# A change to a kernel

A Trainium2 kernel in Tile. Each change is traced through the code before it is run; then its result is given, and at the end why.

## The inputs

From the reference program:

~~~python
D_MODEL = 2048
BATCH = 1
SEQ = 256
DEPTH = 1
D_MIX = D_MODEL
D_FOX = D_MIX // 2
D_HGRN = D_MIX - D_FOX
FOX_HEADS = 8
FOX_HEAD_DIM = D_FOX // FOX_HEADS
HGRN_EXPAND = 128
HGRN_HEADS = D_HGRN // HGRN_EXPAND
HGRN_DV = D_HGRN // HGRN_HEADS
D_FF = 5632
CONV_WIDTH = 3
PLE_DIM = 256
Q_BLOCK = 128
CHUNK = 64
EPS = 1e-6
OFF_FOX_K = D_FOX
OFF_FOX_V = 2 * D_FOX
OFF_FOX_F = 3 * D_FOX
OFF_HG_Q = OFF_FOX_F + FOX_HEADS
OFF_HG_F = OFF_HG_Q + D_HGRN
OFF_HG_I = OFF_HG_F + D_HGRN
OFF_HG_G = OFF_HG_I + D_HGRN
N_IN = OFF_HG_G + D_HGRN
kernel_name = 'fox_hgrn2_parallel_hybrid_block'
_drawn_inputs = setup_inputs
def setup_inputs(seed: int = 0) -> dict:
    key = jax.random.key(seed)
    ks = jax.random.split(key, 20)
    f32 = jnp.float32
    def nrm(k, shape, fan_in):
        return jax.random.normal(k, shape, f32) * fan_in ** -0.5
    def gain(k, shape):
        return 1.0 + 0.01 * jax.random.normal(k, shape, f32)
    return {
        'x': jax.random.normal(ks[0], (BATCH, SEQ, D_MODEL), f32),
        'p': jax.random.normal(ks[1], (DEPTH, BATCH, SEQ, PLE_DIM), f32),
        'g_mix_pre': gain(ks[2], (DEPTH, D_MODEL)),
        'w_in': nrm(ks[3], (DEPTH, D_MODEL, N_IN), D_MODEL),
        'b_fox_f': jax.random.uniform(ks[4], (DEPTH, FOX_HEADS), f32, minval=1.0, maxval=4.0),
        'w_hgrn_lb': 0.1 * jax.random.normal(ks[5], (DEPTH, D_HGRN), f32),
        'g_hgrn_out': gain(ks[6], (DEPTH, HGRN_DV)),
        'w_out': nrm(ks[7], (DEPTH, D_MIX, D_MODEL), D_MIX),
        'g_mix_post': gain(ks[8], (DEPTH, D_MODEL)),
        'g_ffn_pre': gain(ks[9], (DEPTH, D_MODEL)),
        'w_up': nrm(ks[10], (DEPTH, D_MODEL, 2 * D_FF), D_MODEL),
        'conv_w': nrm(ks[11], (DEPTH, CONV_WIDTH, 2 * D_FF), CONV_WIDTH),
        'conv_b': 0.01 * jax.random.normal(ks[12], (DEPTH, 2 * D_FF), f32),
        'w_down': nrm(ks[13], (DEPTH, D_FF, D_MODEL), D_FF),
        'g_ffn_post': gain(ks[14], (DEPTH, D_MODEL)),
        'g_ple_in': gain(ks[15], (DEPTH, D_MODEL)),
        'w_ple_gate': nrm(ks[16], (DEPTH, D_MODEL, D_MODEL), D_MODEL),
        'w_ple_proj': nrm(ks[17], (DEPTH, PLE_DIM, D_MODEL), PLE_DIM),
        'g_ple_post': gain(ks[18], (DEPTH, D_MODEL)),
    }
def setup_inputs(seed=0):
    import zlib
    import numpy as np
    out = dict(_drawn_inputs(seed))
    spreads = {}
    factors = {'g_mix_pre': 3.495,
     'g_hgrn_out': 34.377,
     'g_mix_post': 35.768,
     'g_ffn_pre': 40.4,
     'conv_b': 41.867,
     'g_ffn_post': 184.293,
     'g_ple_in': 175.018,
     'g_ple_post': 200.0}
    for name, (base, spread) in spreads.items():
        noise = np.random.default_rng([zlib.crc32(name.encode()), seed]).standard_normal(out[name].shape)
        drawn = base * np.exp(spread * noise) if base else spread * noise
        out[name] = __import__('jax').numpy.asarray(drawn.astype(out[name].dtype))
    for name, factor in factors.items():
        out[name] = (out[name] * factor).astype(out[name].dtype)
    return out
~~~

## The kernel

This version passes the check below.

~~~python
import numpy as np
from contextlib import ExitStack
import concourse.bass as bass
import concourse.tile as tile
from concourse import mybir
from concourse._compat import with_exitstack
F32 = mybir.dt.float32
F32R = mybir.dt.float32r
I8 = mybir.dt.int8
AF = mybir.ActivationFunctionType
ALU = mybir.AluOpType
AX = mybir.AxisListType
P = 128
S = 256
D = 2048
KT = D // P
NH = 8
FF = 5632
NF = FF // P
PLE = 256
EPS = 1e-6
OFF_K = 1024
OFF_V = 2048
OFF_HQ = 3080
OFF_HF = 4104
OFF_HI = 5128
WPIECE = 1032
LEVELS = (1, 2, 4, 8, 16, 32, 64)
@with_exitstack
def block_kernel(ctx, tc, a, out):
    nc = tc.nc
    x_d = a["x"]
    w_in = a["w_in"][0]
    const = ctx.enter_context(tc.tile_pool(name="const", bufs=1))
    wp = ctx.enter_context(tc.tile_pool(name="wp", bufs=1))
    big = ctx.enter_context(tc.tile_pool(name="big", bufs=1))
    acc_p = ctx.enter_context(tc.tile_pool(name="acc", bufs=4, space=bass.MemoryType.PSUM))
    aux_p = ctx.enter_context(tc.tile_pool(name="aux", bufs=4, space=bass.MemoryType.PSUM))
    vT = const.tile([P, 57], F32, name="vT")
    nc.scalar.dma_start(vT, a["vec"])
    nc.scalar.preload_act_table_set("natural_log_exp_and_others")
    cnt = [0]
    def nm(s):
        cnt[0] += 1
        return f"{s}_{cnt[0]}"
    def acc():
        return acc_p.tile([P, 512], F32, tag="acc", name=nm("acc"))
    def aux():
        return aux_p.tile([P, 512], F32, tag="aux", name=nm("aux"))
    def f32(t):
        return t.bitcast(F32)
    def piece(src, parts=1, pool=None, bufs=3, before=None, into=None):
        k, w = src.shape[1:]
        n = k * w
        raw = wp.tile([P, WPIECE], F32, tag="raw", name=nm("raw"), bufs=4)
        pool = pool or wp
        hi, lo = into or (pool.tile([P, WPIECE], F32R, tag=h, name=nm(h), bufs=bufs) for h in ("hi", "lo"))
        for i in range(parts):
            r = slice(i * n // parts, (i + 1) * n // parts)
            ks = slice(i * k // parts, (i + 1) * k // parts)
            if before:
                before(i)
            nc.sync.dma_start(raw[:, r].rearrange("p (k c) -> p k c", c=w), src[:, ks, :])
            nc.scalar.copy(hi[:, r], raw[:, r])
            nc.vector.tensor_sub(lo[:, r], raw[:, r], f32(hi[:, r]))
        return tuple(t[:, :n].rearrange("p (k c) -> p k c", c=w) for t in (hi, lo))
    def load_late(dst, src):
        tc.keep_in_program_order(nc.sync.dma_start(dst, src))
    def mm3(ps, l, r, first, last):
        nc.tensor.matmul(ps, l[0], r[0], start=first, stop=False)
        nc.tensor.matmul(ps, l[0], r[1], start=False, stop=False)
        nc.tensor.matmul(ps, l[1], r[0], start=False, stop=last)
    def joined(dst, ps, pool, scale=None, bufs=1):
        t = pool.tile([P, S], F32, tag="half", name=nm("half"), bufs=bufs)
        nc.scalar.activation(t, ps[:, S:], AF.Copy, scale=1.0 if scale is None else scale)
        if scale is None:
            nc.vector.tensor_add(dst, ps[:, :S], t)
        else:
            nc.vector.scalar_tensor_tensor(dst, ps[:, :S], scale, t, ALU.mult, ALU.add)
    def k_tiles(w, k0, n, cols):
        return w[k0 * P : (k0 + n) * P, cols].rearrange("(k p) c -> p k c", p=P)
    def feat_tiles(w, col, act_t, pump=None, parts=1, first=None, alloc=None, nt=2):
        ps = [(alloc or acc)() for _ in range(nt)]
        g = 8 // nt
        for kk in range(KT // g):
            before = (lambda i: first(kk, i)) if first else None
            hi, lo = piece(k_tiles(w, kk * g, g, slice(col, col + nt * P)), parts, before=before)
            for k in range(g):
                kt = kk * g + k
                for n in range(nt):
                    f = slice(n * P, (n + 1) * P)
                    both = (ps[n], hi[:, k, f], act_t[2][:, kt, :])
                    cross = (ps[n][:, :S], lo[:, k, f], act_t[0][:, kt, :])
                    for o, l, r in (both, cross) if kt == 0 else (cross, both):
                        wide = r.shape[-1] > S
                        nc.tensor.matmul(o, l, r, start=kt == 0 and wide, stop=kt == KT - 1 and wide)
            if pump:
                pump()
        return ps
    def tok_chunk(w, col, act_t, kts, pump=None, lag=0, width=512, **kw):
        ps = [acc()[:, :width] for _ in range(2)]
        g = 1024 // width
        n = len(kts) // g
        pieces = []
        def part(i, t):
            tt = slice(t * P, (t + 1) * P)
            hi, lo = pieces[i]
            for k in range(g):
                kt = kts[g * i] + k
                mm3(
                    ps[t],
                    (act_t[0][:, kt, tt], act_t[1][:, kt, tt]),
                    (hi[:, k, :], lo[:, k, :]),
                    i == 0 and k == 0,
                    i == n - 1 and k == g - 1,
                )
        for i in range(n + lag):
            if i < n:
                pieces.append(piece(k_tiles(w, kts[g * i], g, slice(col, col + width)), **kw))
                part(i, 0)
            if i >= lag:
                part(i - lag, 1)
            if pump:
                pump()
        return ps
    ident = const.tile([P, P], F32, name="ident")
    nc.gpsimd.memset(ident, 0.0)
    nc.gpsimd.affine_select(
        out=ident, in_=ident, compare_op=ALU.not_equal, fill=1.0, base=0, pattern=[[-1, P]], channel_multiplier=1
    )
    ones = const.tile([P, 256], F32, name="ones")
    nc.gpsimd.memset(ones, 1.0)
    warm = aux()
    for _ in range(4):
        nc.tensor.matmul(warm[:, :S], ones[:, :P], ones, start=True, stop=True)
    mhalf = const.tile([P, 4], F32, name="mhalf")
    nc.gpsimd.memset(mhalf, -0.5)
    def rstd_of(dst, ss, n, width):
        nc.gpsimd.tensor_scalar(dst, ss, 1.0 / width, EPS, ALU.mult, ALU.add)
        nc.gpsimd.tensor_tensor(dst, dst, mhalf[:, :n], ALU.pow)
    def rstd_rows(dst, rstd):
        dg = const.tile([P, S], F32, tag="diag", name=nm("diag"))
        for t in range(2):
            nc.vector.tensor_scalar(dg[:, t * P : (t + 1) * P], ident, rstd[:, t : t + 1], None, ALU.mult)
        ps = aux()
        nc.tensor.matmul(ps[:, :S], ones[:, :P], dg, start=True, stop=True)
        nc.scalar.copy(dst, ps[:, :S])
    junk = const.tile([P, 512], F32, name="junk")
    g_mix, g_ffn, g_ple = (vT[:, i * KT : (i + 1) * KT] for i in range(3))
    g_o = vT[:, 56:57]
    def split_tile(name):
        parts = [big.tile([P, n, 2 * S], F32R, tag=tag, name=f"{name}_{tag}") for n, tag in ((12, "A"), (4, "B"))]
        class View:
            def __init__(self, c0, c1):
                self.cols = slice(c0, c1)
            def __getitem__(self, at):
                p, kt, c = at
                return parts[kt // 12][p, kt % 12, self.cols][:, c]
        return View(0, S), View(S, 2 * S), View(0, 2 * S)
    xT = split_tile("xT")
    rbc = const.tile([P, S], F32, tag="rbc", name="rbc_x")
    rst = const.tile([P, 2], F32, tag="rst", name="rst_x")
    def split_from(ps, g, hi, lo):
        nc.scalar.activation(hi, ps, AF.Copy, scale=g)
        nc.vector.scalar_tensor_tensor(lo, ps, g, f32(hi), ALU.mult, ALU.subtract)
    def rows_to_t(rows, k0, g, dst):
        for kt in (k0, k0 + 1):
            ps = aux()
            for t in range(2):
                nc.tensor.transpose(ps[:, t * P : (t + 1) * P], rows[:, t, kt * P : (kt + 1) * P], ident)
            split_from(ps[:, :S], g[:, kt : kt + 1], dst[0][:, kt, :], dst[1][:, kt, :])
    def sum_sq(dst, src):
        return nc.scalar.activation(junk[:, : src.free_size()], src, AF.Square, accum_out=dst)
    yp = ctx.enter_context(ExitStack())
    yT_pool = yp.enter_context(tc.tile_pool(name="yT", bufs=1))
    yT = tuple(yT_pool.tile([P, KT, S], F32R, name=n) for n in ("yT_hi", "yT_lo"))
    p1 = ctx.enter_context(ExitStack())
    pp = p1.enter_context(tc.tile_pool(name="p1", bufs=1))
    def scr(shape=None, name="s"):
        n = 512 if shape is None else int(np.prod(shape))
        t = pp.tile([P, 512], F32, tag="scr", name=nm(name), bufs=6)[:, :n]
        if shape is not None and len(shape) == 2:
            t = t.rearrange("p (a b) -> p a b", a=shape[0])
        return t
    def load_xt(ci, i):
        kt = ci * 2 + i
        x_ = scr((S,), name="xt")
        nc.sync.dma_start(x_, a["xT"][kt * P : (kt + 1) * P, :])
        split_from(x_, g_mix[:, kt : kt + 1], xT[0][:, kt, :], xT[1][:, kt, :])
    ssx = const.tile([P, 2, 4], F32, name="ssx")
    xrow = [pp.tile([P, 2, 1024], F32, tag=t, name=f"x_{t}") for t in ("v_h", "v_f")]
    def load_x(ci, i):
        t, c = divmod(ci, 4)
        x_ = xrow[t].rearrange("p a b -> p (a b)")[:, c * 512 : (c + 1) * 512]
        nc.sync.dma_start(x_, x_d[t * P : (t + 1) * P, c * 512 : (c + 1) * 512])
        sum_sq(ssx[:, t, c : c + 1], x_)
    def stats_x():
        sst = const.tile([P, 2], F32, tag="sst", name="sst_x")
        nc.vector.tensor_reduce(sst, ssx, axis=AX.X, op=ALU.add)
        rstd_of(rst, sst, 2, D)
        rstd_rows(rbc, rst)
    rst_x = rst
    masks = pp.tile([P, 1024], I8, name="masks")
    dmask = masks[:, 768:]
    keep = pp.tile([P, 512], F32, name="keep")
    nc.gpsimd.memset(keep, 1.0)
    nc.gpsimd.memset(keep.rearrange("p (n c) -> p n c", c=64)[:, :, 0:1], 0.0)
    tri = pp.tile([P, P], F32, name="tri")
    nc.gpsimd.affine_select(
        out=tri, in_=ones[:, :P], compare_op=ALU.is_ge, fill=0.0, base=0, pattern=[[1, P]], channel_multiplier=-1
    )
    lb = pp.tile([P, NH], F32, name="lb")
    oml = pp.tile([P, NH], F32, name="oml")
    wl = vT[:, 48:56]
    lbt = pp.tile([P, 3, NH], F32, name="lbt")
    nc.vector.tensor_sub(lbt[:, 0, :], wl, wl)
    nc.scalar.activation(lbt[:, 0, :], lbt[:, 0, :], AF.Exp)
    nc.vector.reciprocal(lbt[:, 1, :], lbt[:, 0, :])
    nc.vector.tensor_mul(lbt[:, 2, :], lbt[:, 0, :], lbt[:, 1, :])
    nc.vector.tensor_sub(lb, lbt[:, 2, :], lbt[:, 2, :])
    nc.vector.tensor_scalar(oml, lb, -1.0, 1.0, ALU.mult, ALU.add)
    sc = [pp.tile([P, 4, P], F32, name=f"sc{i}") for i in range(4)]
    for i in range(4):
        nc.gpsimd.memset(sc[i], 0.0)
    chk = [pp.tile([P, 4, 64], F32, name=f"chk{i}") for i in range(2)]
    for i in range(2):
        nc.gpsimd.memset(chk[i], 0.0)
    off = [pp.tile([P, 2, P], F32, name=f"off{i}") for i in range(4)]
    cb = pp.tile([P, NH, 3, P], F32, name="cb")
    c_tok = pp.tile([P, 2, NH], F32, name="c_tok")
    bfb = pp.tile([P, NH], F32, name="bfb")
    def pair_tile(tag, name, bufs):
        return pp.tile([P, 2, S], F32, tag=tag, name=nm(name), bufs=bufs)
    side = []
    quota = [0.0, 1.2]
    def pump():
        quota[0] += quota[1]
        n = int(quota[0])
        quota[0] -= n
        while n and side:
            try:
                next(side[0])
                n -= 1
            except StopIteration:
                side.pop(0)
    def log_sigmoid(dst, f, n):
        na = scr((n,), "na")
        nc.vector.scalar_tensor_tensor(na, f, -1.0, f, ALU.mult, ALU.min)
        nc.scalar.activation(na, na, AF.Exp)
        ln = scr((n,), "ln")
        nc.scalar.activation(ln, na, AF.Ln, bias=ones[:, 0:1])
        nc.vector.scalar_tensor_tensor(dst, f, 0.0, ln, ALU.min, ALU.subtract)
        return ln
    def hgrn_scores(pr, F, Q):
        fl = lambda t: t.rearrange("p h t -> p (h t)")
        Ff = fl(F)
        ls = scr(name="ls")
        L = log_sigmoid(ls, Ff, 512)
        xm = scr(name="xm")
        nc.vector.tensor_scalar(xm, Ff, -43.0, None, ALU.max)
        nc.scalar.activation(xm, xm, AF.Exp, scale=-1.0)
        yield
        for h in range(2):
            hs = slice(h * S, (h + 1) * S)
            nc.scalar.activation(
                xm[:, hs], xm[:, hs], AF.Ln, bias=ones[:, 0:1], scale=lb[:, 2 * pr + h : 2 * pr + h + 1]
            )
        nc.vector.tensor_add(ls, ls, xm)
        K = pair_tile("K", "K", 3)
        kx = scr(name="kx")
        nc.vector.scalar_tensor_tensor(kx, Ff, 0.0, L, ALU.max, ALU.add)
        nc.scalar.activation(fl(K), kx, AF.Exp, scale=-1.0)
        yield
        for h in range(2):
            nc.vector.tensor_scalar(K[:, h, :], K[:, h, :], oml[:, 2 * pr + h : 2 * pr + h + 1], None, ALU.mult)
        cum = pair_tile("cum", "cum", 3)
        nc.vector.tensor_tensor_scan(fl(cum), keep, ls, 0.0, ALU.mult, ALU.add)
        yield
        scf = sc[pr]
        ch = chk[pr % 2]
        chunks = [(2 * h + b, h, b * P, o) for h in range(2) for b in range(2) for o in (0, 64)]
        ps = aux()
        for i, h, b, o in chunks:
            ts = slice(b + o, b + o + 64)
            nc.tensor.matmul(ps[o : o + 64, i * 64 : (i + 1) * 64], K[:, h, ts], Q[:, h, ts], start=True, stop=True)
        nc.vector.copy_predicated(ch.rearrange("p a t -> p (a t)"), dmask, ps[:, :256])
        yield
        half = lambda t, B: fl(t).rearrange("p (n w b) -> p n w b", w=2, b=B)
        D64 = None
        for li, B in enumerate(LEVELS):
            nn = 512 // (2 * B)
            c4 = half(cum, B)
            Dt = scr(name="D")
            D4 = Dt.rearrange("p (n w b) -> p n w b", w=2, b=B)
            W = pair_tile("W", "W", 2)
            W4 = half(W, B)
            QK = pair_tile("QK", "QK", 2)
            QK4 = half(QK, B)
            if B < 64:
                r = c4[:, :, 0, B - 1 : B].to_broadcast([P, nn, 2 * B])
                nc.vector.tensor_sub(
                    Dt.rearrange("p (n c) -> p n c", c=2 * B), fl(cum).rearrange("p (n c) -> p n c", c=2 * B), r
                )
                nc.scalar.activation(W4[:, :, 1, :], D4[:, :, 1, :], AF.Exp)
            else:
                r = c4[:, :, 0, B - 1 : B].to_broadcast([P, nn, B])
                nc.vector.tensor_sub(D4[:, :, 0, :], c4[:, :, 0, :], r)
                nc.scalar.activation(W4[:, :, 1, :], c4[:, :, 1, :], AF.Exp)
                D64 = Dt
            nc.scalar.activation(W4[:, :, 0, :], D4[:, :, 0, :], AF.Exp, scale=-1.0)
            nc.vector.tensor_mul(QK4[:, :, 1, :], W4[:, :, 1, :], half(Q, B)[:, :, 1, :])
            nc.vector.tensor_mul(QK4[:, :, 0, :], W4[:, :, 0, :], half(K, B)[:, :, 0, :])
            yield
            ps = aux()
            if B < 64:
                for i, h, b, o in chunks:
                    blk = QK[:, h, b + o : b + o + 64]
                    nc.tensor.matmul(
                        ps[o : o + 64, i * 32 : (i + 1) * 32],
                        blk,
                        blk.rearrange("p (n w b) -> p n w b", w=2, b=B)[:, :, 1, :],
                        start=True,
                        stop=True,
                    )
                nc.vector.copy_predicated(
                    ch.rearrange("p a t -> p (a t)").rearrange("p (n w b) -> p n w b", w=2, b=B)[:, :, 1, :],
                    masks[:, li * P : (li + 1) * P].rearrange("p (n b) -> p n b", b=B),
                    ps[:, :P].rearrange("p (n b) -> p n b", b=B),
                )
            else:
                for o in (0, 64):
                    nc.gpsimd.tensor_copy(scf[o : o + 64, :, o : o + 64], ch[o : o + 64, :, :])
                for i in range(4):
                    blk = QK[:, i // 2, (i % 2) * P : (i % 2 + 1) * P]
                    nc.tensor.matmul(ps[:64, i * 64 : (i + 1) * 64], blk[:, :64], blk[:, 64:], start=True, stop=True)
                nc.scalar.copy(scf[:64, :, 64:], ps[:64, :256].rearrange("p (i t) -> p i t", i=4))
            yield
        c4 = cum.rearrange("p h (c t) -> p h c t", t=64)
        D4 = D64.rearrange("p (h c t) -> p h c t", h=2, t=64)
        Dt = scr(name="D128")
        E4 = Dt.rearrange("p (h c t) -> p h c t", h=2, t=64)
        l1 = c4[:, :, 1, 63:64].to_broadcast([P, 2, 64])
        l2 = c4[:, :, 2, 63:64].to_broadcast([P, 2, 64])
        nc.vector.tensor_sub(E4[:, :, 0, :], D4[:, :, 0, :], l1)
        nc.vector.tensor_sub(E4[:, :, 1, :], c4[:, :, 1, :], l1)
        nc.vector.tensor_add(E4[:, :, 3, :], c4[:, :, 3, :], l2)
        W = pair_tile("W", "W", 2)
        W4 = W.rearrange("p h (c t) -> p h c t", t=64)
        QK = pair_tile("QK", "QK", 2)
        E3 = Dt.rearrange("p (h t) -> p h t", h=2)
        nc.scalar.activation(W[:, :, :P], E3[:, :, :P], AF.Exp, scale=-1.0)
        nc.scalar.activation(W4[:, :, 2, :], c4[:, :, 2, :], AF.Exp)
        nc.scalar.activation(W4[:, :, 3, :], E4[:, :, 3, :], AF.Exp)
        nc.vector.tensor_mul(QK[:, :, :P], W[:, :, :P], K[:, :, :P])
        nc.vector.tensor_mul(QK[:, :, P:], W[:, :, P:], Q[:, :, P:])
        yield
        ps = aux()
        for h in range(2):
            nc.tensor.matmul(ps[:, h * P : (h + 1) * P], QK[:, h, :P], QK[:, h, P:], start=True, stop=True)
        nc.scalar.copy(off[pr].rearrange("p h t -> p (h t)"), ps[:, :256])
        yield
    def hgrn_out(pr, sg):
        ps = aux()
        for h in range(2):
            fs = slice((2 * pr + h) * P, (2 * pr + h + 1) * P)
            o0 = ps[:, 2 * h * P : (2 * h + 1) * P]
            o1 = ps[:, (2 * h + 1) * P : (2 * h + 2) * P]
            nc.tensor.matmul(o0, sc[pr][:, 2 * h, :], v_h[:, 0, fs], start=True, stop=True)
            nc.tensor.matmul(o1, off[pr][:, h, :], v_h[:, 0, fs], start=True, stop=False)
            nc.tensor.matmul(o1, sc[pr][:, 2 * h + 1, :], v_h[:, 1, fs], start=False, stop=True)
        so = pp.tile([P, 4], F32, tag="so", name=nm("so"), bufs=2)
        for i in range(4):
            sum_sq(so[:, i : i + 1], ps[:, i * P : (i + 1) * P])
        ro = pp.tile([P, 4], F32, tag="ro", name=nm("ro"), bufs=2)
        rstd_of(ro, so, 4, P)
        yield
        y = scr((4, P), "y")
        for h in range(2):
            fs = slice((2 * pr + h) * P, (2 * pr + h + 1) * P)
            for b in range(2):
                i = 2 * h + b
                nc.vector.scalar_tensor_tensor(
                    y[:, i, :], ps[:, i * P : (i + 1) * P], ro[:, i : i + 1], sg[:, b, fs], ALU.mult, ALU.mult
                )
        yield
        pt = aux()
        for i in range(4):
            nc.tensor.transpose(pt[:, i * P : (i + 1) * P], y[:, i, :], ident)
        k0 = NH + 2 * pr
        split_from(
            pt.rearrange("p (k t) -> p k t", k=2), g_o, yT[0][:, k0 : k0 + 2, :], yT[1][:, k0 : k0 + 2, :]
        )
        yield
    def fox_gates(fa):
        f2 = fa.rearrange("p t h -> p (t h)")
        ls = scr((2, NH), "lsf")
        log_sigmoid(ls.rearrange("p t h -> p (t h)"), f2, 2 * NH)
        ps = aux()
        nc.tensor.matmul(ps[:, :NH], tri, ls[:, 0, :], start=True, stop=True)
        nc.tensor.matmul(ps[:, NH : 2 * NH], ones[:, :P], ls[:, 0, :], start=True, stop=False)
        nc.tensor.matmul(ps[:, NH : 2 * NH], tri, ls[:, 1, :], start=False, stop=True)
        nc.vector.tensor_copy(c_tok.rearrange("p t h -> p (t h)"), ps[:, : 2 * NH])
        yield
        pt = aux()
        for t in range(2):
            nc.tensor.transpose(pt[:NH, t * P : (t + 1) * P], c_tok[:, t, :], ident)
        cT = scr((S,), "cT")
        nc.vector.tensor_copy(cT[:NH, :], pt[:NH, :S])
        flat = pp.tile([1, NH, S], F32, tag="sg", name="cflat")
        nc.scalar.dma_start(flat, cT[:NH, :])
        for h in range(NH):
            nc.gpsimd.partition_broadcast(cb[:, h, 1:3, :].rearrange("p a t -> p (a t)"), flat[:, h, :])
        for s_, d_ in ((1, 0), (2, 2)):
            nc.gpsimd.affine_select(
                out=cb[:, :, d_, :], in_=cb[:, :, s_, :], compare_op=ALU.is_ge, fill=1e30, base=0,
                pattern=[[0, NH], [-1, P]], channel_multiplier=1,
            )
        yield
    def fox_head(h, QT, KTt):
        ps = aux()
        nc.tensor.matmul(ps[:, :P], QT[:, :P], KTt[:, :P], start=True, stop=True)
        nc.tensor.matmul(ps[:, P : 3 * P], QT[:, P:], KTt, start=True, stop=True)
        L = scr((3 * P,), "L")
        cbh = cb[:, h, :, :].rearrange("p a t -> p (a t)")
        rng = (slice(0, P), slice(P, 3 * P))
        nmx = pp.tile([P, 2], F32, tag="nmx", name=nm("nmx"), bufs=4)
        for t in range(2):
            nc.vector.scalar_tensor_tensor(
                L[:, rng[t]], ps[:, rng[t]], c_tok[:, t, h : h + 1], cbh[:, rng[t]], ALU.add, ALU.subtract
            )
        yield
        rs = pp.tile([P, 2], F32, tag="rs", name=nm("rs"), bufs=4)
        for t in range(2):
            nc.vector.tensor_reduce(nmx[:, t : t + 1], L[:, rng[t]], axis=AX.X, op=ALU.max, negate=True)
            nc.scalar.activation(L[:, rng[t]], L[:, rng[t]], AF.Exp, bias=nmx[:, t : t + 1], accum_out=rs[:, t : t + 1])
        nc.vector.reciprocal(rs, rs)
        for t in range(2):
            nc.vector.tensor_scalar(L[:, rng[t]], L[:, rng[t]], rs[:, t : t + 1], None, ALU.mult)
        yield
        pt = aux()
        for i in range(3):
            nc.tensor.transpose(pt[:, i * P : (i + 1) * P], L[:, i * P : (i + 1) * P], ident)
        PT = scr((3 * P,), "PT")
        nc.scalar.copy(PT, pt[:, : 3 * P])
        po = aux()
        fs = slice(h * P, (h + 1) * P)
        nc.tensor.matmul(po[:, :P], v_f[:, 0, fs], PT[:, :P], start=True, stop=True)
        nc.tensor.matmul(po[:, P:S], v_f[:, 0, fs], PT[:, P : 2 * P], start=True, stop=False)
        nc.tensor.matmul(po[:, P:S], v_f[:, 1, fs], PT[:, 2 * P :], start=False, stop=True)
        nc.scalar.copy(yT[0][:, h, :], po[:, :S])
        nc.vector.tensor_sub(yT[1][:, h, :], po[:, :S], f32(yT[0][:, h, :]))
        yield
    def by_rows(dst):
        for n in range(2):
            nc.gpsimd.tensor_mul(dst[:, n, :], dst[:, n, :], rbc)
    def drain_feat(dst, ps, scale=None, rows=True):
        for n in range(2):
            joined(dst[:, n, :], ps[n], pp, scale)
        if rows:
            by_rows(dst)
    fps = feat_tiles(w_in, OFF_HF, xT, None, 2, load_xt, aux, nt=4)
    Fs = [pair_tile("F", "F", 2) for _ in range(2)]
    for i in range(2):
        drain_feat(Fs[i], fps[2 * i : 2 * i + 2], rows=False)
    qps = feat_tiles(w_in, OFF_HQ, xT, None, 1, load_x, nt=4)
    stats_x()
    for i in range(2):
        half, mt = slice(i * 512, (i + 1) * 512), scr(name="mt")
        nc.scalar.dma_start(mt, a["masks"][:, half])
        nc.gpsimd.tensor_copy(masks[:, half], mt)
    nc.scalar.dma_start(bfb, a["b_fox_f"].broadcast_to([P, NH]))
    for i in range(2):
        by_rows(Fs[i])
        Q = pair_tile("Q", "Q", 3)
        drain_feat(Q, qps[2 * i : 2 * i + 2])
        side.append(hgrn_scores(i, Fs[i], Q))
    for pr in range(2, 4):
        F = pair_tile("F", "F", 2)
        drain_feat(F, feat_tiles(w_in, OFF_HF + pr * 256, xT, pump))
        Q = pair_tile("Q", "Q", 3)
        drain_feat(Q, feat_tiles(w_in, OFF_HQ + pr * 256, xT, pump))
        side.append(hgrn_scores(pr, F, Q))
    v_h = pp.tile([P, 2, 1024], F32, tag="v_h", name="v_h")
    for c in range(2):
        ps = tok_chunk(w_in, OFF_HI + c * 512, xT, list(range(KT)), pump)
        for t in range(2):
            nc.scalar.activation(v_h[:, t, c * 512 : (c + 1) * 512], ps[t], AF.Copy, scale=rst_x[:, t : t + 1])
    fps = [[acc() for _ in range(2)] for _ in range(2)] + [[aux() for _ in range(2)]]
    for kt in range(KT):
        hi, lo = (t[:, 0, :] for t in piece(k_tiles(w_in, kt, 1, slice(OFF_V, OFF_V + 1032))))
        for c in range(3):
            cs = slice(c * 344, (c + 1) * 344)
            for t in range(2):
                tt = slice(t * P, (t + 1) * P)
                mm3(
                    fps[c][t][:, :344], (xT[0][:, kt, tt], xT[1][:, kt, tt]), (hi[:, cs], lo[:, cs]),
                    kt == 0, kt == KT - 1,
                )
        pump()
    v_f = pp.tile([P, 2, 1024], F32, tag="v_f", name="v_f")
    fa = pp.tile([P, 2, NH], F32, name="fa")
    for c in range(3):
        w = 344 if c < 2 else 336
        for t in range(2):
            nc.scalar.activation(
                v_f[:, t, c * 344 : c * 344 + w], fps[c][t][:, :w], AF.Copy, scale=rst_x[:, t : t + 1]
            )
            if c == 2:
                nc.vector.scalar_tensor_tensor(
                    fa[:, t, :], fps[c][t][:, 336:344], rst_x[:, t : t + 1], bfb, ALU.mult, ALU.add
                )
    side.append(fox_gates(fa))
    sg = pp.tile([P, 2, 1024], F32, tag="sg", name="sg")
    for c in range(2):
        ps = tok_chunk(w_in, OFF_HI + 1024 + c * 512, xT, list(range(KT)), pump)
        for t in range(2):
            nc.scalar.activation(sg[:, t, c * 512 : (c + 1) * 512], ps[t], AF.Silu, scale=rst_x[:, t : t + 1])
    for pr in range(4):
        side.append(hgrn_out(pr, sg))
    for pr in range(4):
        QT = pair_tile("Q", "QT", 3)
        drain_feat(QT, feat_tiles(w_in, pr * 256, xT, pump), float(P) ** -0.5)
        KTt = pair_tile("K", "KT", 3)
        drain_feat(KTt, feat_tiles(w_in, OFF_K + pr * 256, xT, pump))
        for h in range(2):
            side.append(fox_head(2 * pr + h, QT[:, h, :], KTt[:, h, :]))
    while side:
        pump()
    p1.close()
    hp = ctx.enter_context(tc.tile_pool(name="hp", bufs=1, side="right"))
    hres = hp.tile([P, 2, D], F32, name="hres")
    pT = tuple(hp.tile([P, 2, S], F32R, name=n) for n in ("pT_hi", "pT_lo"))
    e01 = hp.tile([P, 2, 1024], F32, name="e01")
    p2 = ctx.enter_context(ExitStack())
    p2p = p2.enter_context(tc.tile_pool(name="p2", bufs=1))
    pin = p2p.tile([P, 2, S], F32, name="pin")
    def split_p():
        tc.keep_in_program_order(nc.scalar.copy(pT[0], pin))
        tc.keep_in_program_order(nc.vector.tensor_sub(pT[1], pin, f32(pT[0])))
    def e_piece(c, **kw):
        return piece(k_tiles(a["w_ple_proj"][0], 0, 2, slice(c * 512, (c + 1) * 512)), **kw)
    def e_chunk(w):
        ps = [acc(), acc()]
        for t in range(2):
            tt = slice(t * P, (t + 1) * P)
            for k in range(2):
                mm3(ps[t], (pT[0][:, k, tt], pT[1][:, k, tt]), (w[0][:, k, :], w[1][:, k, :]), k == 0, k == 1)
        return ps
    def chunked_post(w, act_t, kts, gname, gb, mg, ss, c_e, e_kw, load):
        eps, ew = [], []
        for c in range(4):
            cs = slice(c * 512, (c + 1) * 512)
            if c == 3:
                ew = [e_piece(c_e + i, **e_kw[i]) for i in range(2)]
            ps = tok_chunk(w, c * 512, act_t, kts)
            if c == 0:
                load_late(gb, a[gname].broadcast_to([P, D]))
            if c in load:
                load[c]()
            if c == 3:
                eps.append(e_chunk(ew[0]))
            for t in range(2):
                sum_sq(ss[:, t, c : c + 1], ps[t])
                nc.vector.tensor_mul(mg[:, t, cs], ps[t], gb[:, cs])
        eps.append(e_chunk(ew[1]))
        return eps
    pin_order = tc.keep_in_program_order
    def e_drain(ps, c, dst):
        for t in range(2):
            pin_order(nc.scalar.copy(dst[:, t, c * 512 : (c + 1) * 512], ps[t]))
    def residual(mg, ss, g, dst, name, eps, e_dst, r_out):
        e_drain(eps[0], 0, e_dst)
        st = const.tile([P, 2], F32, tag="sst", name=nm("sst"))
        nc.vector.tensor_reduce(st, ss, axis=AX.X, op=ALU.add)
        r = const.tile([P, 2], F32, tag="rst2", name=nm("rst2"))
        rstd_of(r, st, 2, D)
        ss2 = const.tile([P, 2, 4], F32, tag="ss2", name=nm("ss2"))
        def add(c):
            cs = slice(c * 512, (c + 1) * 512)
            for t in range(2):
                pin_order(
                    nc.vector.scalar_tensor_tensor(
                        hres[:, t, cs], mg[:, t, cs], r[:, t : t + 1], hres[:, t, cs], ALU.mult, ALU.add
                    )
                )
        def squares(i):
            c, t = divmod(i, 2)
            pin_order(sum_sq(ss2[:, t, c : c + 1], hres[:, t, c * 512 : (c + 1) * 512]))
        add(0)
        add(1)
        rows_to_t(hres, 0, g, dst)
        e_drain(eps[1], 1, e_dst)
        rows_to_t(hres, 2, g, dst)
        add(2)
        add(3)
        for k0 in range(4, KT, 2):
            yield
            rows_to_t(hres, k0, g, dst)
            if k0 > 4:
                squares(k0 // 2 - 3)
        yield
        squares(5)
        squares(6)
        squares(7)
        st = const.tile([P, 2], F32, tag="sst", name=nm("sst"))
        nc.vector.tensor_reduce(st, ss2, axis=AX.X, op=ALU.add)
        rstd_of(r_out, st, 2, D)
    mg = p2p.tile([P, 2, D], F32, name="mg")
    gb = p2p.tile([P, D], F32, name="gb1")
    ss = const.tile([P, 2, 4], F32, tag="ss", name="ss_mix")
    kts = list(range(NH, KT)) + list(range(NH))
    load = {
        0: lambda: load_late(pin, k_tiles(a["pT"], 0, 2, slice(0, S))),
        1: lambda: load_late(hres[:, 0, :], x_d[:P, :]),
        2: lambda: (load_late(hres[:, 1, :], x_d[P:, :]), split_p()),
    }
    eps = chunked_post(a["w_out"][0], yT, kts, "g_mix_post", gb, mg, ss, 0, [dict(pool=p2p, bufs=2)] * 2, load)
    hT = split_tile("h1T")
    rst = const.tile([P, 2], F32, tag="rst", name="rst_h1")
    h1_steps = residual(mg, ss, g_ffn, hT, "h1", eps, e01, rst)
    next(h1_steps)
    p2.close()
    yp.close()
    p3 = ctx.enter_context(ExitStack())
    p3p = p3.enter_context(tc.tile_pool(name="p3", bufs=1))
    cv = p3p.tile([P, 4, 88], F32, name="cv")
    nc.scalar.dma_start(cv, a["conv"])
    act = tuple(p3p.tile([P, NF, S], F32R, name=n) for n in ("act_hi", "act_lo"))
    p3x = ctx.enter_context(ExitStack())
    p3s = p3x.enter_context(tc.tile_pool(name="p3s", bufs=1))
    def conv(ps, j):
        u = p3s.tile([P, S], F32, tag="u", name=nm("u"), bufs=2)
        joined(u, ps, p3s, bufs=2)
        nc.gpsimd.tensor_mul(u, u, rbc1)
        c = p3s.tile([P, S], F32, tag="c", name=nm("c"), bufs=3)
        nc.scalar.activation(c, u, AF.Identity, scale=cv[:, 2, j : j + 1], bias=cv[:, 3, j : j + 1])
        nc.vector.scalar_tensor_tensor(c[:, 1:], u[:, : S - 1], cv[:, 1, j : j + 1], c[:, 1:], ALU.mult, ALU.add)
        nc.vector.scalar_tensor_tensor(c[:, 2:], u[:, : S - 2], cv[:, 0, j : j + 1], c[:, 2:], ALU.mult, ALU.add)
        return c
    w_up = a["w_up"][0]
    def gate_tile(ps, j, s_):
        nc.scalar.activation(s_, conv(ps, j), AF.Silu)
    def up_tile(ps, j, s_):
        c = conv(ps, NF + j)
        nc.vector.tensor_mul(c, c, s_)
        nc.scalar.copy(act[0][:, j, :], c)
        nc.vector.tensor_sub(act[1][:, j, :], c, f32(act[0][:, j, :]))
    rbc1 = const.tile([P, S], F32, tag="rbc", name="rbc_h1")
    def h1_step(last):
        next(h1_steps, None)
        if last:
            rstd_rows(rbc1, rst)
    todo = [(h1_step, (i == 6,)) for i in range(7)]
    def pump3():
        if todo:
            f, args = todo.pop(0)
            f(*args)
    for gr in range(NF // 4):
        js = range(4 * gr, 4 * gr + 4)
        gates = [p3s.tile([P, S], F32, tag="sgate", name=nm("sgate"), bufs=5) for _ in js]
        for f, col, alloc in ((gate_tile, 0, acc), (up_tile, FF, aux)):
            ps = feat_tiles(w_up, col + gr * 512, hT, pump3, alloc=alloc, nt=4)
            todo += [(f, (ps[n], j, gates[n])) for n, j in enumerate(js)]
    while todo:
        pump3()
    p3x.close()
    p4x = ctx.enter_context(ExitStack())
    p4p = p4x.enter_context(tc.tile_pool(name="p4", bufs=1))
    fgb = big.tile([P, 3, D], F32, tag="A", name="fgb")
    fg, gb2 = fgb[:, :2, :], fgb[:, 2, :]
    eb = big.tile([P, 2, 1024], F32R, tag="B", name="eb")
    e_kw = [dict(pool=p4p, bufs=1), dict(into=(eb[:, 0, :], eb[:, 1, :]))]
    ss = const.tile([P, 2, 4], F32, tag="ss", name="ss_ff")
    eps = chunked_post(a["w_down"][0], act, list(range(NF)), "g_ffn_post", gb2, fg, ss, 2, e_kw, {})
    p4x.close()
    p3.close()
    p5 = ctx.enter_context(tc.tile_pool(name="p5", bufs=1))
    h2T = tuple(p5.tile([P, KT, S], F32R, name=n) for n in ("h2T_hi", "h2T_lo"))
    e23 = p5.tile([P, 2, 1024], F32, name="e23")
    rst3 = const.tile([P, 2], F32, tag="rst", name="rst_h2")
    h2_steps = residual(fg, ss, g_ple, h2T, "h2", eps, e23, rst3)
    next(h2_steps)
    gb3 = p5.tile([P, D], F32, name="gb3")
    ss = const.tile([P, 2, 5], F32, name="ss_ple")
    cols = ((0, 512), (512, 512), (1024, 512), (1536, 256), (1792, 256))
    e_at = lambda t, c, w: (e01 if c < 1024 else e23)[:, t, c % 1024 : c % 1024 + w]
    for i, (c, w) in enumerate(cols):
        kw = dict(lag=4, pool=p5, bufs=5) if i == 4 else {}
        ps = tok_chunk(a["w_ple_gate"][0], c, h2T, list(range(KT)), lambda: next(h2_steps, None), width=w, **kw)
        if i == 0:
            load_late(gb3, a["g_ple_post"].broadcast_to([P, D]))
        for t in range(2):
            e = e_at(t, c, w)
            gt = p5.tile([P, 512], F32, tag="gt", name=nm("gt"), bufs=2)[:, :w]
            nc.scalar.activation(gt, ps[t], AF.Sigmoid, scale=rst3[:, t : t + 1])
            nc.vector.tensor_mul(gt, e, gt)
            sum_sq(ss[:, t, i : i + 1], gt)
            nc.vector.tensor_mul(e, gt, gb3[:, c : c + w])
    for t in range(2):
        st = const.tile([P, 1], F32, tag="st5", name=nm("st5"), bufs=2)
        nc.vector.tensor_reduce(st, ss[:, t, :], axis=AX.X, op=ALU.add)
        r = const.tile([P, 1], F32, tag="rst5", name=nm("rst5"), bufs=2)
        rstd_of(r, st, 1, D)
        for c in range(0, D, 512):
            cs = slice(c, c + 512)
            e = e_at(t, c, 512)
            nc.vector.scalar_tensor_tensor(e, e, r, hres[:, t, cs], ALU.mult, ALU.add)
            nc.sync.dma_start(out[t * P : (t + 1) * P, cs], e)
_WEIGHTS = ("w_in", "w_out", "w_up", "w_down", "w_ple_gate", "w_ple_proj")
_ROWS = ("b_fox_f", "g_mix_post", "g_ffn_post", "g_ple_post")
def chunk_masks():
    s_ = np.arange(P)[:, None] % 64
    t_ = np.arange(64)[None, :]
    cols = []
    for B in LEVELS[:6]:
        m = (s_ // (2 * B) == t_ // (2 * B)) & (s_ % (2 * B) < B)
        cols.append(np.tile(m[:, t_[0] % (2 * B) >= B], (1, 4)))
    cols.append(np.tile(s_ == t_, (1, 4)))
    return np.concatenate(cols, axis=1).astype(np.float32)
def layouts(inputs):
    f = {n: np.asarray(inputs[n]) for n in inputs}
    cols = lambda v: v.reshape(-1, P).T
    arrays = {n: f[n] for n in _WEIGHTS + _ROWS}
    arrays["x"] = f["x"][0]
    arrays["xT"] = f["x"][0].T
    arrays["pT"] = f["p"][0, 0].T
    arrays["vec"] = np.concatenate(
        [cols(f[n][0]) for n in ("g_mix_pre", "g_ffn_pre", "g_ple_in", "w_hgrn_lb", "g_hgrn_out")], axis=1
    )
    taps = [f["conv_w"][0, 0], f["conv_w"][0, 1], f["conv_w"][0, 2], f["conv_b"][0]]
    arrays["conv"] = np.stack([cols(v) for v in taps], axis=1)
    arrays["masks"] = chunk_masks()
    return {n: np.ascontiguousarray(v) for n, v in arrays.items()}
def build(arrays):
    import concourse.bacc as _bacc
    nc = _bacc.Bacc("TRN2", target_bir_lowering=False, num_devices=1)
    aps = {n: nc.dram_tensor(f"in_{n}_dram", v.shape, F32, kind="ExternalInput").ap() for n, v in arrays.items()}
    out = nc.dram_tensor("out_0_dram", (1, S, D), F32, kind="ExternalOutput").ap()
    with tile.TileContext(nc) as tc:
        block_kernel(tc, aps, out[0])
    return nc
def kernel(**inputs):
    from concourse.bass_utils import run_bass_kernel_spmd as _run
    arrays = layouts(inputs)
    nc = build(arrays)
    r = _run(nc, [{f"in_{n}_dram": v for n, v in arrays.items()}], core_ids=[0])
    return r.results[0]["out_0_dram"]
~~~

## The check

Each version is built for the chip and then run in the instruction-level simulator with its race detector on. The run must end, and the outputs must be finite and agree with the reference within bounds. A version can fail by a data race, a semaphore race, a deadlock, NaN or inf, wrong values, a read of memory that it has not written, or a refusal by the build. The simulator fills memory that was never written with NaN and refuses most reads of bytes that still belong to an earlier tile. Tile gives a tile its slot at its first write; tiles of one tag take their slots in the order in which the code first writes them, while other ready work may be reordered; a deadlock over slots is found when the kernel is built.

## Change 1, to the kernel above

~~~diff
--- before.py
+++ after.py
@@ -138,12 +138,14 @@
     def rstd_of(dst, ss, n, width):
         nc.gpsimd.tensor_scalar(dst, ss, 1.0 / width, EPS, ALU.mult, ALU.add)
         nc.gpsimd.tensor_tensor(dst, dst, mhalf[:, :n], ALU.pow)
-    def rstd_rows(dst, rstd):
+    def rstd_diag(rstd):
         dg = const.tile([P, S], F32, tag="diag", name=nm("diag"))
         for t in range(2):
             nc.vector.tensor_scalar(dg[:, t * P : (t + 1) * P], ident, rstd[:, t : t + 1], None, ALU.mult)
+        return dg
+    def rstd_bcast(dst, dg):
         ps = aux()
-        nc.tensor.matmul(ps[:, :S], ones[:, :P], dg, start=True, stop=True)
+        tc.keep_in_program_order(nc.tensor.matmul(ps[:, :S], ones[:, :P], dg, start=True, stop=True))
         nc.scalar.copy(dst, ps[:, :S])
     junk = const.tile([P, 512], F32, name="junk")
     g_mix, g_ffn, g_ple = (vT[:, i * KT : (i + 1) * KT] for i in range(3))
@@ -198,7 +200,7 @@
         sst = const.tile([P, 2], F32, tag="sst", name="sst_x")
         nc.vector.tensor_reduce(sst, ssx, axis=AX.X, op=ALU.add)
         rstd_of(rst, sst, 2, D)
-        rstd_rows(rbc, rst)
+        rstd_bcast(rbc, rstd_diag(rst))
     rst_x = rst
     masks = pp.tile([P, 1024], I8, name="masks")
     dmask = masks[:, 768:]
@@ -226,13 +228,14 @@
     for i in range(2):
         nc.gpsimd.memset(chk[i], 0.0)
     off = [pp.tile([P, 2, P], F32, name=f"off{i}") for i in range(4)]
-    cb = pp.tile([P, NH, 3, P], F32, name="cb")
+    lev = pp.tile([P, 6, 2, S], F32, tag="cb", name="lev")
     c_tok = pp.tile([P, 2, NH], F32, name="c_tok")
     bfb = pp.tile([P, NH], F32, name="bfb")
     def pair_tile(tag, name, bufs):
         return pp.tile([P, 2, S], F32, tag=tag, name=nm(name), bufs=bufs)
     side = []
-    quota = [0.0, 1.2]
+    cbs = []
+    quota = [0.0, 1.0]
     def pump():
         quota[0] += quota[1]
         n = int(quota[0])
@@ -279,62 +282,80 @@
         scf = sc[pr]
         ch = chk[pr % 2]
         chunks = [(2 * h + b, h, b * P, o) for h in range(2) for b in range(2) for o in (0, 64)]
-        ps = aux()
-        for i, h, b, o in chunks:
-            ts = slice(b + o, b + o + 64)
-            nc.tensor.matmul(ps[o : o + 64, i * 64 : (i + 1) * 64], K[:, h, ts], Q[:, h, ts], start=True, stop=True)
-        nc.vector.copy_predicated(ch.rearrange("p a t -> p (a t)"), dmask, ps[:, :256])
-        yield
         half = lambda t, B: fl(t).rearrange("p (n w b) -> p n w b", w=2, b=B)
-        D64 = None
-        for li, B in enumerate(LEVELS):
+        def operands(li):
+            B = LEVELS[li]
             nn = 512 // (2 * B)
             c4 = half(cum, B)
             Dt = scr(name="D")
             D4 = Dt.rearrange("p (n w b) -> p n w b", w=2, b=B)
             W = pair_tile("W", "W", 2)
             W4 = half(W, B)
-            QK = pair_tile("QK", "QK", 2)
-            QK4 = half(QK, B)
             if B < 64:
+                QK = lev[:, li, :, :]
                 r = c4[:, :, 0, B - 1 : B].to_broadcast([P, nn, 2 * B])
                 nc.vector.tensor_sub(
                     Dt.rearrange("p (n c) -> p n c", c=2 * B), fl(cum).rearrange("p (n c) -> p n c", c=2 * B), r
                 )
                 nc.scalar.activation(W4[:, :, 1, :], D4[:, :, 1, :], AF.Exp)
             else:
+                QK = pair_tile("QK", "QK", 2)
                 r = c4[:, :, 0, B - 1 : B].to_broadcast([P, nn, B])
                 nc.vector.tensor_sub(D4[:, :, 0, :], c4[:, :, 0, :], r)
                 nc.scalar.activation(W4[:, :, 1, :], c4[:, :, 1, :], AF.Exp)
-                D64 = Dt
             nc.scalar.activation(W4[:, :, 0, :], D4[:, :, 0, :], AF.Exp, scale=-1.0)
+            QK4 = half(QK, B)
             nc.vector.tensor_mul(QK4[:, :, 1, :], W4[:, :, 1, :], half(Q, B)[:, :, 1, :])
             nc.vector.tensor_mul(QK4[:, :, 0, :], W4[:, :, 0, :], half(K, B)[:, :, 0, :])
-            yield
+            return QK, Dt
+        def products(lis):
             ps = aux()
-            if B < 64:
+            for n, li in enumerate(lis):
+                QK, B = lev[:, li, :, :], LEVELS[li]
                 for i, h, b, o in chunks:
                     blk = QK[:, h, b + o : b + o + 64]
                     nc.tensor.matmul(
-                        ps[o : o + 64, i * 32 : (i + 1) * 32],
+                        ps[o : o + 64, n * P + i * 32 : n * P + (i + 1) * 32],
                         blk,
                         blk.rearrange("p (n w b) -> p n w b", w=2, b=B)[:, :, 1, :],
                         start=True,
                         stop=True,
                     )
+            return ps
+        def take(lis, ps):
+            for n, li in enumerate(lis):
+                B = LEVELS[li]
                 nc.vector.copy_predicated(
                     ch.rearrange("p a t -> p (a t)").rearrange("p (n w b) -> p n w b", w=2, b=B)[:, :, 1, :],
                     masks[:, li * P : (li + 1) * P].rearrange("p (n b) -> p n b", b=B),
-                    ps[:, :P].rearrange("p (n b) -> p n b", b=B),
+                    ps[:, n * P : (n + 1) * P].rearrange("p (n b) -> p n b", b=B),
                 )
-            else:
-                for o in (0, 64):
-                    nc.gpsimd.tensor_copy(scf[o : o + 64, :, o : o + 64], ch[o : o + 64, :, :])
-                for i in range(4):
-                    blk = QK[:, i // 2, (i % 2) * P : (i % 2 + 1) * P]
-                    nc.tensor.matmul(ps[:64, i * 64 : (i + 1) * 64], blk[:, :64], blk[:, 64:], start=True, stop=True)
-                nc.scalar.copy(scf[:64, :, 64:], ps[:64, :256].rearrange("p (i t) -> p i t", i=4))
+        for li in range(3):
+            operands(li)
             yield
+        dg = aux()
+        for i, h, b, o in chunks:
+            ts = slice(b + o, b + o + 64)
+            nc.tensor.matmul(dg[o : o + 64, i * 64 : (i + 1) * 64], K[:, h, ts], Q[:, h, ts], start=True, stop=True)
+        ps = products(range(3))
+        nc.vector.copy_predicated(ch.rearrange("p a t -> p (a t)"), dmask, dg[:, :256])
+        take(range(3), ps)
+        yield
+        for li in range(3, 6):
+            operands(li)
+            yield
+        QK, D64 = operands(6)
+        yield
+        ps = products(range(3, 6))
+        p64 = aux()
+        for i in range(4):
+            blk = QK[:, i // 2, (i % 2) * P : (i % 2 + 1) * P]
+            nc.tensor.matmul(p64[:64, i * 64 : (i + 1) * 64], blk[:, :64], blk[:, 64:], start=True, stop=True)
+        take(range(3, 6), ps)
+        for o in (0, 64):
+            nc.gpsimd.tensor_copy(scf[o : o + 64, :, o : o + 64], ch[o : o + 64, :, :])
+        nc.scalar.copy(scf[:64, :, 64:], p64[:64, :256].rearrange("p (i t) -> p i t", i=4))
+        yield
         c4 = cum.rearrange("p h (c t) -> p h c t", t=64)
         D4 = D64.rearrange("p (h c t) -> p h c t", h=2, t=64)
         Dt = scr(name="D128")
@@ -392,6 +413,8 @@
         )
         yield
     def fox_gates(fa):
+        cb = pp.tile([P, NH, 3, P], F32, tag="cb", name="cb")
+        cbs.append(cb)
         f2 = fa.rearrange("p t h -> p (t h)")
         ls = scr((2, NH), "lsf")
         log_sigmoid(ls.rearrange("p t h -> p (t h)"), f2, 2 * NH)
@@ -421,7 +444,7 @@
         nc.tensor.matmul(ps[:, :P], QT[:, :P], KTt[:, :P], start=True, stop=True)
         nc.tensor.matmul(ps[:, P : 3 * P], QT[:, P:], KTt, start=True, stop=True)
         L = scr((3 * P,), "L")
-        cbh = cb[:, h, :, :].rearrange("p a t -> p (a t)")
+        cbh = cbs[0][:, h, :, :].rearrange("p a t -> p (a t)")
         rng = (slice(0, P), slice(P, 3 * P))
         nmx = pp.tile([P, 2], F32, tag="nmx", name=nm("nmx"), bufs=4)
         for t in range(2):
@@ -596,10 +619,8 @@
         for k0 in range(4, KT, 2):
             yield
             rows_to_t(hres, k0, g, dst)
-            if k0 > 4:
-                squares(k0 // 2 - 3)
-        yield
-        squares(5)
+            squares(k0 // 2 - 2)
+        yield
         squares(6)
         squares(7)
         st = const.tile([P, 2], F32, tag="sst", name=nm("sst"))
@@ -646,11 +667,11 @@
         nc.scalar.copy(act[0][:, j, :], c)
         nc.vector.tensor_sub(act[1][:, j, :], c, f32(act[0][:, j, :]))
     rbc1 = const.tile([P, S], F32, tag="rbc", name="rbc_h1")
-    def h1_step(last):
+    h1_diag = []
+    def h1_end():
         next(h1_steps, None)
-        if last:
-            rstd_rows(rbc1, rst)
-    todo = [(h1_step, (i == 6,)) for i in range(7)]
+        h1_diag.append(rstd_diag(rst))
+    todo = [(next, (h1_steps,))] * 6 + [(h1_end, ()), (lambda: rstd_bcast(rbc1, h1_diag[0]), ())]
     def pump3():
         if todo:
             f, args = todo.pop(0)
~~~

### Trace

1. The diff, hunk by hunk.
- `rstd_rows` splits into `rstd_diag` (tag `diag`) and `rstd_bcast` (one `aux` bank); the matmul is pinned in program order.
- `stats_x` calls the pair.
- `cb` is replaced by `lev`, `[P, 6, 2, S]`, tag `cb`, pool `pp`, `bufs=1`; `quota` goes from 1.2 to 1.0.
- `hgrn_scores`: levels 0 to 5 write `lev`, products are batched three per `aux` bank, and yields move.
- `fox_gates` allocates `cb` under tag `cb`; `fox_head` reads `cbs[0]`.
- `residual`: the `squares` index shifts by one.
- `todo` grows to 8 entries.

2. Space and the shared tag. `lev` is 6·2·256·4 = 12288 bytes and `cb` is 8·3·128·4 = 12288, one slot, so nothing grows. `side` runs `side[0]` to exhaustion, so every `lev` access of the four pairs is traced before `fox_gates` writes `cb`, and all `fox_head` calls come after it. `cbs[0]` exists by then.

3. `lev` contents. `operands` writes halves `w=1` and `w=0` of `QK4`, all 512 columns of the level, before `products` reads them. `products` fills columns `n*128 + i*32`, the last being 352:384, on both partition halves; `take` reads `n*128:(n+1)*128`. Each matmul has `start=True, stop=True`. The Trainium skill, "PSUM — Partial Sum Buffer", states that the first-matmul flag clears bits and not data, so earlier columns survive. The `dmask` copy and the level masks select disjoint elements of `ch`, and the GpSimd copies `ch` to `scf` (SBUF only) follow `take(range(3, 6), ps)`.

4. `scr` slots (`bufs=6`). Per pair: `ls, na, ln, xm, kx`, seven `D`, `D128`. `D64` is read right after `D128` is allocated, one allocation later. Inside a step at most `ls, ln, xm, kx` are live. No seventh live tile arises.

5. `squares`. `k0` = 4, 6, …, 14 gives indices 0 to 5, then 6 and 7 follow the last yield: all eight `ss2` columns are written. `add(0..3)` precede the first yield, so `hres` is final.

6. `todo`. After `next(h1_steps)` the generator has six loop yields left in total: resumes 1 to 5 stop at the loop yields for `k0` = 6 … 14, resume 6 does `k0=14` and stops at the bare `yield`. Six plain `next` calls raise nothing; `h1_end` finishes the generator and writes `rst`. With `nt=4`, `g=2`, a call has 8 pumps; the pump after `kk` writes k-tiles `2kk+4, 2kk+5`, needed at `kk+2`. The eighth pump writes `rbc1`, before the first `gate_tile` is popped in the next call. That call's four `aux` tiles come after the `rstd_bcast` tile, whose reader is traced earlier. Closed.

7. Yield count of `hgrn_scores`. Old: 3 + 1 + 14 + 2 = 20. New: 3 + 3 + 1 + 3 + 1 + 1 + 2 = 14. In `pump`, `StopIteration` does not decrement `n`, so each pump at quota 1.0 executes exactly one yield-ending step. Four pairs need 56 pumps.

8. Pump count. With `nt=2`, `g=4`, `feat_tiles` pumps 4 times; `tok_chunk` at width 512 has `g=2`, `n=8`, so 8 pumps.
- `for pr in range(2, 4)`: pumps 1 to 16.
- `v_h` chunks: 17 to 32.
- `fps` loop over `kt`: 33 to 48, pump 33+kt.
- `sg` chunks: 49 to 64.
Pair 0 runs at 1–14, pair 1 at 15–28, pair 2 at 29–42, pair 3 at 43–56, `fox_gates` at 57–58.

9. Do `F`, `Q` slots cycle? The F tile of pair 2 (`bufs=2`) is drained after pump 4; `Fs[0]` is last read in step 2. The F tile of pair 3 is drained after pump 12 and needs the slot of `Fs[1]`, whose readers are traced at pumps 15 and 16. The old timing: pair 1 began at step 21, pump 18, also after the drain, so the drain already waited. Those readers need only `scr` slots and ScalarE/VectorE, and ready work may be reordered. The blocked drain holds two `acc` banks of four and no `half` slot problem beyond one: `joined` writes `half` (`bufs=1`) then waits on `F`; the readers of `Fs[1]` do not use `half`. Their `scr` order depends on pair 0 finishing, which needs neither. Q of pair 3 (`bufs=3`) is drained after pump 16; the first Q was last read at pump 13. No cycle.

10. `aux` pressure in the `fps` loop. `fps[2]` holds 2 of 4 `aux` banks through pumps 33–48. Pair 2 step 7 falls at pump 35 and takes `dg` and `ps`; step 12 at pump 40 takes `ps` and `p64`; step 14 takes one. Two are free. The readers of `dg` and `ps` are in the same step and need no further bank. Total 4, which fits exactly. Pair 3 step 7 falls at pump 49, after the drains.

11. `xrow` tags. `v_h` and `v_f` reuse slots whose readers end in `load_x`; unchanged.

12. Tag `sg`, `bufs=1`, shared by `flat` ("cflat") and `sg`. Which is written first in code order? Old timing: 80 steps at 1.2 per pump end near pump 67, less the 16+16+16 = 48 and 16 `sg` pumps = 64; so `fox_gates` ran after both `sg` chunks, near pump 68–69. That put `flat` after `sg` while `hgrn_out`, the readers of `sg`, come later in `side`. This disagrees with a passing kernel only if those readers depend on `flat`: `hgrn_out` step 2 writes `y = scr(...)`, after `cT` in tag order; `cT` is written without waiting, and only the DMA into `flat` waits. `fox_head` waits on `cb`. So the old order is `sg`, then `flat`, and it resolves.

13. New timing. The first `sg` chunk pumps 49–56, then `nc.scalar.activation(sg[:, t, c * 512 : ...` with `c=0` is traced: the first write of `sg`. `flat` is first written at pump 58, in the second chunk. The order stays `sg`, then `flat`. Does `sg` get released without `flat`? Its last readers are `hgrn_out(3)` step 2. `scr` allocations after `cT`: `y` for pairs 0 to 3, four tiles, with `cT` held until the DMA: at most five of six slots, and each `y` is freed by its transposes. `pt` is freed by the copy to `cT`. The later `fox_head` tiles `L`, `ps`, `pt` block on `cb`, but their first writes follow those of `hgrn_out` in code order. `hgrn_out` runs at pumps 59 onward? It is appended only after the `sg` loop, so pumps 59–64 find `side` empty and no read precedes the second chunk's write.

14. `Q`/`K` slots in the last loop. All `hgrn_scores` are traced by pump 56. `hgrn_out` takes 12 steps, pumps 65–76; heads start at 77, three steps each; the loop pumps 65–96. `QT` of `pr=3` is drained after pump 92, `KTt` after 96; heads 0 and 1 finish at 82, freeing the first slots. `hgrn_out` holds `ps` across yields plus `pt`: two banks.

15. The pinned matmul in `stats_x` follows the `qps` matmuls, whose pieces and `load_x` DMAs do not depend on `rbc`. Its `aux` tile needs an `fps` bank, freed by `drain_feat(..., rows=False)`, traced earlier. In the FFN it follows gate matmuls that need only `hT`. The body of `keep_in_program_order` is not printed.

16. Forecast. No race, unwritten read or slot cycle was found. The riskiest new access is the write of `cb` into the slot of `lev`, closed by `next(side[0])` running pair 3 to its end first; next is the exact fit of four `aux` banks in step 10. The version is expected to pass.

Verdict before the run: it passes the check (chance of passing: 80 in 100).

### Result

The version passed the check. It also gave the right result on a Trainium2 chip.

## Why change 1 passed

A near version deadlocked:

~~~text
DeadlockException: Deadlock detected!
Tile u_847_4945 (needed by I-4948, InstTensorTensor from kernel.py::77) is waiting for a slot of tag 'u' of pool 'p3s' (bufs=2); all of that tag's slots are held by u_835_4881, u_841_4913.
Tile aux_831_4856 (needed by I-4857, InstMatmult from kernel.py::148) is waiting for a slot of tag 'aux' of pool 'aux' (bufs=4); all of that tag's slots are held by aux_820_4805, aux_821_4806, aux_822_4807, aux_823_4808.
Tile half_874_5062 (needed by I-5063, InstActivation from kernel.py::75) is waiting for a slot of tag 'half' of pool 'p3s' (bufs=2); all of that tag's slots are held by half_848_4946, half_854_4978.
[cut]
~~~

From that version to this one:

~~~diff
--- before.py
+++ after.py
@@ -146,5 +146,5 @@
     def rstd_bcast(dst, dg):
         ps = aux()
-        nc.tensor.matmul(ps[:, :S], ones[:, :P], dg, start=True, stop=True)
+        tc.keep_in_program_order(nc.tensor.matmul(ps[:, :S], ones[:, :P], dg, start=True, stop=True))
         nc.scalar.copy(dst, ps[:, :S])
     junk = const.tile([P, 512], F32, name="junk")
@@ -620,10 +620,7 @@
             yield
             rows_to_t(hres, k0, g, dst)
-            if k0 > 4:
-                squares(k0 // 2 - 3)
-        yield
-        squares(5)
+            squares(k0 // 2 - 2)
+        yield
         squares(6)
-        yield
         squares(7)
         st = const.tile([P, 2], F32, tag="sst", name=nm("sst"))
@@ -672,7 +669,8 @@
     rbc1 = const.tile([P, S], F32, tag="rbc", name="rbc_h1")
     h1_diag = []
-    todo = [(next, (h1_steps, None))] * 8
-    todo.append((lambda: h1_diag.append(rstd_diag(rst)), ()))
-    todo.append((lambda: rstd_bcast(rbc1, h1_diag[0]), ()))
+    def h1_end():
+        next(h1_steps, None)
+        h1_diag.append(rstd_diag(rst))
+    todo = [(next, (h1_steps,))] * 6 + [(h1_end, ()), (lambda: rstd_bcast(rbc1, h1_diag[0]), ())]
     def pump3():
         if todo:
~~~

The tightest place is the pump on which `rstd_bcast(rbc1, h1_diag[0])` is traced. The gate call of `feat_tiles` pumps 8 times, and `todo` has 6 + 2 = 8 entries. The broadcast therefore writes its `aux` tile before the up call first writes its four.

The deciding rule comes from the check's description and the message: a tile gets its slot at its first write, in code order within a tag, and keeps it until its readers finish.

The near version had 10 entries, so the broadcast fell on the second pump of the up call. The name counter fits. After `aux_820` to `aux_823` come three names for a piece, one for `diag` and three for the next piece, then `aux_831`. The message places its matmul at `kernel.py::148`, which the diff shows as the matmul of `rstd_bcast`.

The up banks are freed only through `joined(u, ps, p3s, bufs=2)`. Both `u` slots, `u_835` and `u_841`, wait at `nc.gpsimd.tensor_mul(u, u, rbc1)`, and `rbc1` waits for an `aux` bank. Tile found the cycle while building, so no program existed.

Dropping one `yield` from `residual` and merging its last resume with `rstd_diag` in `h1_end` removes two entries. The kernel before the change was protected the same way, with `rstd_rows` on pump 7. Whether the pinned matmul is needed was not run.

The trace in hindsight. Step 6 decided it: "That call's four `aux` tiles come after the `rstd_bcast` tile" closes the cycle that the near version hit. The same step has one false count, "six loop yields left": five loop yields remain (`k0` = 6 to 14) plus the bare `yield`. Its walk of the resumes is right.

Step 16 ranked `cb`/`lev` and the banks of step 10 as riskiest and omitted the eight-entry fit, which has no spare pump. Step 15 rested on the unprinted `keep_in_program_order`. The build settles the slot doubts of steps 9, 10, 13 and 14.

To carry over. When a change moves deferred work that takes a PSUM tile to another pump, count the pumps to see whether its first write lands before or after a call that fills every slot of that tag. If it lands after, check whether the readers of those slots depend on its result.
